# A change to a kernel

A Trainium2 kernel in Tile. Each change is traced through the code before it is run; then its result is given, and at the end why.

## The inputs

From the reference program:

~~~python
D_MODEL = 1024
BATCH = 1
SEQ = 2048
DEPTH = 2
DEC_BATCH = 8
DEC_SEQ = 4
PAST_LEN = 4096
PAGE_SIZE = 128
N_A_LAYERS = DEPTH // 2
N_B_LAYERS = DEPTH - N_A_LAYERS
EXPAND = 2
BRANCH_WIDTH = EXPAND * D_MODEL
A_HEADS = 4
A_KEY_WIDTH = D_MODEL // 2
A_HEAD_DK = A_KEY_WIDTH // A_HEADS
A_HEAD_DV = BRANCH_WIDTH // A_HEADS
A_GATE_RANK = 16
A_GATE_NORMALIZER = 16.0
A_CHUNK = 64
A_IN_WIDTH = 2 * A_KEY_WIDTH + 2 * BRANCH_WIDTH + A_GATE_RANK
B_HEAD_DIM = 64
B_HEADS = BRANCH_WIDTH // B_HEAD_DIM
B_KV_HEADS = 4
B_GROUP = B_HEADS // B_KV_HEADS
B_KV_WIDTH = B_KV_HEADS * B_HEAD_DIM
B_IN_WIDTH = 2 * BRANCH_WIDTH
WINDOW = 128
SWA_BLOCK = 128
ROPE_THETA = 10000.0
RMS_EPS = 1e-6
kernel_name = 'yoco_gla_swa_sink_decoder_step'
_drawn_inputs = setup_inputs
def setup_inputs(seed: int = 0) -> dict:
    key = jax.random.key(seed)
    ks = jax.random.split(key, 24)
    def nrm(k, shape, scale):
        return jax.random.normal(k, shape, jnp.float32) * scale
    win_buf = min(WINDOW, PAST_LEN)
    return {
        'x_prompt': nrm(ks[0], (BATCH, SEQ, D_MODEL), 1.0),
        'x_sample': nrm(ks[1], (DEC_BATCH, DEC_SEQ, D_MODEL), 1.0),
        'state_gla': nrm(ks[2], (N_A_LAYERS, DEC_BATCH, A_HEADS, A_HEAD_DK, A_HEAD_DV), 0.5),
        'cache_swa_k': nrm(ks[3], (DEC_BATCH, win_buf, B_KV_HEADS, B_HEAD_DIM), 1.0),
        'cache_swa_v': nrm(ks[4], (DEC_BATCH, win_buf, B_KV_HEADS, B_HEAD_DIM), 1.0),
        'a_norm': 1.0 + nrm(ks[5], (N_A_LAYERS, D_MODEL), 0.02),
        'a_w_in': nrm(ks[6], (N_A_LAYERS, D_MODEL, A_IN_WIDTH), D_MODEL ** -0.5),
        'a_w_gate2': nrm(ks[7], (N_A_LAYERS, A_GATE_RANK, A_KEY_WIDTH), A_GATE_RANK ** -0.5),
        'a_b_gate': nrm(ks[8], (N_A_LAYERS, A_KEY_WIDTH), 0.1),
        'a_out_norm': 1.0 + nrm(ks[9], (N_A_LAYERS, A_HEAD_DV), 0.02),
        'a_w_out': nrm(ks[10], (N_A_LAYERS, BRANCH_WIDTH, D_MODEL), BRANCH_WIDTH ** -0.5),
        'kv_norm': 1.0 + nrm(ks[11], (D_MODEL,), 0.02),
        'w_k': nrm(ks[12], (D_MODEL, B_KV_WIDTH), D_MODEL ** -0.5),
        'w_v': nrm(ks[13], (D_MODEL, B_KV_WIDTH), D_MODEL ** -0.5),
        'k_norm': 1.0 + nrm(ks[14], (B_HEAD_DIM,), 0.02),
        'b_norm': 1.0 + nrm(ks[15], (N_B_LAYERS, D_MODEL), 0.02),
        'b_w_in': nrm(ks[16], (N_B_LAYERS, D_MODEL, B_IN_WIDTH), D_MODEL ** -0.5),
        'b_q_norm': 1.0 + nrm(ks[17], (N_B_LAYERS, B_HEAD_DIM), 0.02),
        'b_sinks': nrm(ks[18], (N_B_LAYERS, B_HEADS), 0.5),
        'b_w_out': nrm(ks[19], (N_B_LAYERS, BRANCH_WIDTH, D_MODEL), BRANCH_WIDTH ** -0.5),
    }
def setup_inputs(seed=0):
    import zlib
    import numpy as np
    out = dict(_drawn_inputs(seed))
    spreads = {}
    factors = {'a_out_norm': 5.524,
     'kv_norm': 2.755,
     'k_norm': 2.936,
     'b_norm': 8.0,
     'b_q_norm': 8.0,
     'b_sinks': 58.857}
    for name, (base, spread) in spreads.items():
        noise = np.random.default_rng([zlib.crc32(name.encode()), seed]).standard_normal(out[name].shape)
        drawn = base * np.exp(spread * noise) if base else spread * noise
        out[name] = __import__('jax').numpy.asarray(drawn.astype(out[name].dtype))
    for name, factor in factors.items():
        out[name] = (out[name] * factor).astype(out[name].dtype)
    return out
~~~

## The kernel

This version passes the check below. Parts that the changes do not touch are left out, as marked.

~~~python
from contextlib import ExitStack
import numpy as np
import concourse.bass as bass
import concourse.tile as tile
from concourse import mybir
from concourse.masks import make_identity
F32 = mybir.dt.float32
F16 = mybir.dt.float16
BF16 = mybir.dt.bfloat16
U8 = mybir.dt.uint8
AF = mybir.ActivationFunctionType
ALU = mybir.AluOpType
AX = mybir.AxisListType
PSUM = bass.MemoryType.PSUM
DRAM = bass.MemoryType.DRAM
P = 128
D = 1024
SEQ = 2048
NCH = SEQ // P
NBL = 4
KT = D // P
AH, DK, DV = 4, 128, 512
RANK = 16
HD = 64
NKV = 4
GRP = 8
NS, TS = 8, 4
# ... lines 28 to 34 left out
SW = 1024.0
# ... lines 36 to 38 left out
SOG = 16.0
OSC = 1.0 / (SOG * SW)
# ... lines 41 to 43 left out
NW = 12
# ... lines 45 to 49 left out
PR = (1, 4, 2, 0)
class Ctx:
    pass
def build(tc, i, o):
    nc = tc.nc
    ctx = ExitStack()
    with ctx:
        cp = ctx.enter_context(tc.tile_pool(name="cp", bufs=1))
        sb = ctx.enter_context(tc.tile_pool(name="sb", bufs=2))
        ps = ctx.enter_context(tc.tile_pool(name="ps", bufs=1, space=PSUM))
        dr = ctx.enter_context(tc.tile_pool(name="dr", bufs=1, space=DRAM))
        _body(tc, nc, cp, sb, ps, dr, i, o)
def _body(tc, nc, cp, sb, ps, dr, i, o):
    uniq = [0]
    def nm(s):
        uniq[0] += 1
        return f"{s}_{uniq[0]}"
    def T(tag, shape, dt, bufs=None):
        return sb.tile(shape, dt, tag=tag, name=nm(tag), **({} if bufs is None else {"bufs": bufs}))
    def PT(tag, shape, dt=F32, bufs=1):
        return ps.tile(shape, dt, tag=tag, name=nm(tag), bufs=bufs)
# ... lines 71 to 73 left out
    def order(x):
        if pin[0] and pin[1] is not None:
# ... lines 76 to 82 left out
    def later(dst, src, q=nc.sync):
        tc.keep_in_program_order(q.dma_start(dst, src))
# ... lines 85 to 103 left out
    def gain(t, src, load):
        load(t, src.rearrange("(k p) -> p k", p=P))
        dve.tensor_scalar(t, t, SW, None, ALU.mult)
    gs_a, gs_kv, gs_b = (C(n, [P, KT], F32) for n in ("gsa", "gskv", "gsb"))
    gs_o = C("gso", [P, 4], F32)
    gain(gs_a, i["a_norm"][0], nc.scalar.dma_start)
    kvS = C("kvS", [SMP, 2, NKV, HD], F32)
    hsd = dr.tile([SMP, D], F32, tag="hsd", name="hsd")
# ... lines 112 to 117 stand in the diff
        done = 0
        for n, f in enumerate(main):
            f()
            upto = len(fill) * (n + 1) // len(main)
            for g in fill[done:upto]:
                g()
            done = upto
        for g in fill[done:]:
            g()
    def run(steps):
        for f in steps:
            f()
    def mix(a, b):
        out = []
        weave([lambda f=f: out.append(f) for f in a], [lambda f=f: out.append(f) for f in b])
        return out
    def behind(steps, n):
# ... lines 135 to 137 left out
        return [lambda f=f: one(f) for f in steps]
    def rsqrt(ss, n, a, b, k=1, r=None):
        m = T("rs_m", [P, 8], F32, 4)
        r = T("rs_r", [P, 8], F32, 6) if r is None else r
        pool.tensor_scalar(m[:n, :k], ss, a, b, ALU.mult, ALU.add)
        pool.tensor_tensor(r[:n, :k], m[:n, :k], mhalf[:n, :k], ALU.pow)
        return r
    def split(dst, src, sc=None, eng=dve):
        hi, lo = dst
        if sc is None:
# ... lines 148 to 152 left out
    class Unit:
# ... lines 154 to 156 left out
        def steps(self):
            if self.pre is not None:
                return [self.fetch]
            return [lambda half=half: self.load(half) for half in range(2)]
        def convert(self, half, dst):
# ... lines 162 to 164 left out
            for n, (off, w, src) in enumerate(self.parts):
                if self.groups:
                    g, z = self.groups, len(self.parts)
                    to = raw.rearrange("p (g z d) -> p z g d", z=z, g=g)[:, n]
                    nc.sync.dma_start(to, src[half * P : (half + 1) * P].rearrange("p (g d) -> p g d", g=g))
                    continue
                nc.sync.dma_start(
                    raw.rearrange("p (k c) -> p k c", c=ncol)[:, :, off : off + w],
                    src[half * nk * P : (half + 1) * nk * P].rearrange("(k p) c -> p k c", p=P),
                )
            if gs is None:
                split((dst(0), dst(1)), raw, SW)
                return
            for n in range(nk):
                d = slice(n * ncol, (n + 1) * ncol)
                k = self.kts[half * nk + n]
                split((dst(0)[:, d], dst(1)[:, d]), raw[:, d], gs[:, k : k + 1])
        def load(self, half):
            if self.t is None:
                self.t = T("W", [P, 2, 1024], F16, NW)
            self.convert(half, lambda hl: self.t[:, hl, half * 512 : half * 512 + 512])
        def prepare(self):
            uniq[0] += 1
            self.pre = dr.tile([P, 2, 1024], F16, tag=f"pre{uniq[0]}", name=f"pre{uniq[0]}")
            def one(half):
                t = T("pst", [P, 2, 512], F16, 2)
                self.convert(half, lambda hl: t[:, hl])
                nc.gpsimd.dma_start(self.pre[:, :, half * 512 : half * 512 + 512], t)
            return behind([lambda half=half: one(half) for half in range(2)], 200)
        def fetch(self):
            self.t = T("W", [P, 2, 1024], F16, NW)
            nc.sync.dma_start(self.t, self.pre)
        def __call__(self, k, hl, s):
            return self.t.rearrange("p z (k c) -> p z k c", c=self.ncol)[:, hl, k, s]
    ALL = slice(0, None)
    class Cols:
        def __init__(self, w, c0, ncol, gs, ng):
            self.per = 1024 // ncol
            self.units = []
            for u in range(w.shape[0] // P // self.per):
                k0 = u * self.per
                self.units.append(Unit([(0, ncol, w[k0 * P : (k0 + self.per) * P, c0 : c0 + ncol])], ncol, gs, [(k0 + n) % ng for n in range(self.per)]))
        def steps(self):
            return [f for u in self.units for f in u.steps()]
        def prepare(self):
            return [f for u in self.units for f in u.prepare()]
        def __call__(self, kt, hl, s=ALL):
            return self.units[kt // self.per](kt % self.per, hl, s)
        def cols(self, n):
            return [lambda kt, hl, x=x: self(kt, hl, slice(x * P, (x + 1) * P)) for x in range(n)]
    PASSES = ((0, 0), (0, 1), (1, 0))
    def proj_steps(out, lhs, rhs, nk, per=4):
        todo = [(k, n, a, b) for k in range(nk) for n, (a, b) in enumerate(PASSES)]
        box = []
        def step(part):
            if not box:
                box.append(out())
# ... lines 222 to 228 stand in the diff
        if both:
            junk = T("S", [P, 512], F32, 1)
            dve.tensor_tensor_reduce(junk, xh[1], xh[1], 1.0, 0.0, ALU.mult, ALU.add, ss[:, 1:2])
        else:
            act(junk[:n], xh[1], AF.Square, accum_out=ss[:n, 1:2])
        dve.tensor_tensor(ss[:n, 2:3], ss[:n, 0:1], ss[:n, 1:2], ALU.add)
        r = rsqrt(ss[:n, 2:3], n, 1.0 / D / SU / SU, EPS / SU / SU)
        xt = [T("ogT", [P, D], F16, 2) for _ in range(2)]
        for half in range(2):
            cs = slice(half * 512, half * 512 + 512)
            if both is None:
                pool.tensor_scalar(xh[half], xh[half], r[:n, 0:1], None, ALU.mult)
                split((xt[0][:n, cs], xt[1][:n, cs]), xh[half], eng=pool)
# ... lines 242 to 248 stand in the diff
    nc.scalar.dma_start(wg_raw, i["a_w_in"][0, :, 5120:5136].rearrange("(k p) c -> p k c", p=P))
    wg = T("ogTs", [P, KT, 6 * RANK], F16, 1)
    w2 = T("w2", [6 * RANK, 512], F16, 1)
    gl = T("gl", [6 * RANK, NBL, 512], F16, 1)
    gls = C("gls", [6 * RANK, SMP], F16)
    def split_wg():
        pool.tensor_tensor(wg_raw, wg_raw, gs_a.unsqueeze(2).to_broadcast([P, KT, RANK]), ALU.mult)
        pool.tensor_copy(wg[:, :, :RANK], wg_raw)
# ... lines 257 to 259 left out
    def load_w2():
# ... lines 261 to 264 left out
        lo = slice(2 * RANK, 4 * RANK)
        dve.scalar_tensor_tensor(w2[lo], raw[lo], SW, w2[lo], ALU.mult, ALU.subtract)
    def glow(u, n, dst):
        pg = PT("tr", [P, 512], bufs=2)
        for k in range(KT):
            for b in range(2):
                mm(pg[: 6 * RANK, :n], wg[:, k, :], u[:, k, b, :], start=k == 0 and b == 0, stop=k == KT - 1 and b == 1)
        act(dst, pg[: 6 * RANK, :n], AF.Copy, scale=DESC * SQ)
        lo = slice(4 * RANK, 6 * RANK)
        dve.scalar_tensor_tensor(dst[lo], pg[lo, :n], DESC * SQ, dst[lo], ALU.mult, ALU.subtract)
    def logs(g, h, n, mask, bt):
        pz = PT("tr", [P, 512], bufs=2)
        mm(pz[:, :n], w2[:, h * P : (h + 1) * P], g, start=True, stop=True)
        t = T("E", [P, 512], F32, 2)
# ... lines 279 to 282 left out
        z = T("E", [P, 512], F32, 2)
        dve.tensor_scalar(z[:, :n], pz[:, :n], bgate[:, AH + h : AH + h + 1], 0.0, ALU.add, ALU.min)
        dve.scalar_tensor_tensor(z[:, :n], z[:, :n], sc, t[:, :n], ALU.mult, ALU.subtract)
        dve.tensor_tensor_scan(bt[:, :n], mask, z[:, :n], 0.0, ALU.mult, ALU.add)
    def u_steps(j):
        def chunk(c):
            if j > 0:
                t = T("W", [P, D], F32, NW)
                xh = [t[:, :512], t[:, 512:]]
            else:
                xh = [T("v", [P, 512], F32, 4) if c > 1 else T(tag, [P, 512], F32, 2) for tag in ("st", "sth")]
            for half in range(2):
                nc.sync.dma_start(xh[half], i["x_prompt"][0, j * 512 + c * P : j * 512 + (c + 1) * P, half * 512 : half * 512 + 512])
            norm_T(xh, P, lambda hl: uT[j][:, :, hl, c * P : (c + 1) * P], j == 0)
        return behind([lambda c=c: chunk(c) for c in range(4)], 20 if j > 0 else 0)
    def glow_u(j):
        glow(uT[j], 512, gl[:, j])
    xs_in = i["x_sample"].flatten_outer_dims()
    def us_step():
        t = T("W", [SMP, D], F32, NW)
        nc.sync.dma_start(t, xs_in)
        xh = [t[:, :512], t[:, 512:]]
        norm_T(xh, SMP, lambda hl: uTs[:, :, hl, :])
# ... lines 306 to 308 left out
    def head_weights(h):
# ... lines 310 to 314 left out
        w.q = lambda kt, hl: w.qk[kt // 4](kt % 4, hl, slice(0, P))
        w.k = lambda kt, hl: w.qk[kt // 4](kt % 4, hl, slice(P, 2 * P))
        w.v = Cols(w_in, 1024 + h * DV, 512, gs_a, KT)
        w.g = Cols(w_in, 3072 + h * DV, 512, gs_a, KT)
        return w
    class Blk:
        def __init__(self, h, j, w):
            self.h, self.j, self.w = h, j, w
            self.v, self.sg = {}, {}
        def qk_steps(self):
            out = []
            for w, at in ((self.w.q, "q"), (self.w.k, "k")):
                st, box = proj_steps(lambda: PT("pj", [P, 512], bufs=2), w, lambda k, b: uT[self.j][:, k, b, :], KT)
                def fin(at=at, box=box):
                    t = T(at + "T", [P, 512], F32, 1)
                    act(t, box[0], AF.Copy, scale=DESC * SQ)
                    setattr(self, at, t)
                out += st + [fin]
            def lg():
                self.bt = T("bt", [P, 512], F32, 2)
                logs(gl[:, self.j], self.h, 512, rmask, self.bt)
# ... lines 336 to 338 left out
        def qk_first(self):
            pt = [PT("pj", [P, 512], bufs=2) for _ in range(2)]
            def chunk(c):
                s = slice(c * P, (c + 1) * P)
                for w, t in zip((self.w.q, self.w.k), pt):
                    for k in range(KT):
                        for n, (a, b) in enumerate(PASSES):
                            mm(t[:, s], w(k, a), uT[0][:, k, b, s], start=k == 0 and n == 0, stop=k == KT - 1 and n == 2)
            def fin():
                for at, t in zip("qk", pt):
                    x = T(at + "T", [P, 512], F32, 1)
                    act(x, t, AF.Copy, scale=DESC * SQ)
                    setattr(self, at, x)
                self.bt = T("bt", [P, 512], F32, 2)
                logs(gl[:, 0], self.h, 512, rmask, self.bt)
            return [lambda c=c: chunk(c) for c in range(4)], fin
        def vg_steps(self, c, which_=(0, 1)):
            out = []
            for which in which_:
                w = (self.w.v, self.w.g)[which]
                st, box = proj_steps(lambda: PT("pj", [P, 512], bufs=2), lambda k, a: uT[self.j][:, k, a, c * P : (c + 1) * P], w, KT)
                def fin(which=which, box=box):
                    if which == 0:
                        v = T("v", [P, 2, 512], F16, 4)
                        split((v[:, 0], v[:, 1]), box[0], DESC * SQ)
                        self.v[c] = v
                    else:
                        s = T("sg", [P, 512], F32, 4)
                        act(s, box[0], AF.Tanh, scale=0.5 * DESC)
                        dve.scalar_tensor_tensor(s, s, 1.0, box[0], ALU.add, ALU.mult)
                        self.sg[c] = s
                out += st + [fin]
            return out
        def level_steps(self):
            def diag():
                S = self.S = T("S", [P, 512], F32, 1)
                Sv = S.rearrange("p (c t) -> p c t", t=P)
                E = T("E", [P, 512], F32, 2)
                dve.tensor_tensor(E, self.q, self.k, ALU.mult)
                X = T("X", [P, 2, 512], F16, 2)
# ... lines 379 to 384 left out
            def level(li, m):
                bt, S, qT, kT = self.bt, self.S, self.q, self.k
# ... lines 387 to 389 left out
                E = T("E", [P, 512], F32, 2)
# ... lines 391 to 403 left out
                X = T("X", [P, 2, 512], F16, 2)
# ... lines 405 to 444 left out
        def chunk_steps(self, c):
            s = slice(c * P, (c + 1) * P)
            h, j = self.h, self.j
            first = j == 0 and c == 0
            last = j == NBL - 1 and c == 3
            box = {}
            def kv():
# ... lines 452 to 471 left out
            def upd():
                sn = box["sn"]
                if last:
                    fin = T("E", [P, 512], F32, 2)
# ... lines 476 to 491 left out
    def spill_og(og, dst, h, eng):
        ot = T("ogT", [P, 2, 512], F16, 2)
        split((ot[:, 0], ot[:, 1]), og, eng=eng)
        nc.sync.dma_start(dst[:, :, h * 512 : (h + 1) * 512], ot)
    def sproj_steps(tiles, nk, act_hi_lo):
        box = []
# ... lines 498 to 510 left out
        def total(dst, x0, x1, scale):
            for a in range(x0, x1, 1):
                if a == x0 or a % 8 == 0:
                    b = min(x1, a // 8 * 8 + 8)
                    src = box[a // 8][:, a % 8 : b - a // 8 * 8]
                    d = dst[:, a - x0 : b - x0]
                    act(d, src[:, :, 1], AF.Copy, scale=scale)
                    dve.scalar_tensor_tensor(d, src[:, :, 0], scale, d, ALU.mult, ALU.add)
        return [lambda x=x, w=w: one(x, w) for x, w in enumerate(tiles)], total
    def silu2(g):
        t = T("sq2", [P, 4, SMP], F32, 1)
        act(t, g, AF.Tanh, scale=0.5 * DESC)
        dve.scalar_tensor_tensor(g, t, 1.0, g, ALU.add, ALU.mult)
    ogTs = [None]
    class SampleA:
        def __init__(self, h, w):
            self.h, self.w = h, w
        def proj_steps(self):
            w = self.w
            st, total = sproj_steps([w.q, w.k] + w.v.cols(4) + w.g.cols(4), KT, lambda: uTs)
            def fin():
                self.qkv = T("sqk", [P, 6, SMP], F32, 1)
                total(self.qkv, 0, 6, DESC * SQ)
                self.sg = T("ssg", [P, 4, SMP], F32, 1)
                total(self.sg, 6, 10, 1.0)
                silu2(self.sg)
            if self.h == 0:
                st.append(lambda: glow(uTs, SMP, gls))
            return st + [fin]
        def steps(self):
# ... lines 541 to 548 left out
            def diag():
                if h == 0:
                    ogTs[0] = T("ogTs", [P, 16, 2, SMP], F16, 1)
                bx["bt"] = T("sbt", [P, SMP], F32, 1)
                logs(gls, h, SMP, rms, bx["bt"])
                qs, ks = self.qkv[:, 0, :], self.qkv[:, 1, :]
                S = bx["S"] = T("S", [96, SMP], F32, 1)
                X0 = dup3(T("ssm", [P, 2, 3, SMP], F16, 1), ks)
                X1 = dup3(T("sq2", [P, 2, 3, SMP], F16, 1), qs)
                pd = PT("lev", [P, 512])
                for n, (a, b) in enumerate(PASSES):
                    mm(pd[:96, :SMP], f(X0, a), X1[:, b, 0, :], start=n == 0, stop=n == 2)
                dve.tensor_tensor(S, pd[:96, :SMP], id3, ALU.mult)
            def level(li, m):
                bt, S = bx["bt"], bx["S"]
                qs, ks = self.qkv[:, 0, :], self.qkv[:, 1, :]
                vw = lambda t: vw_(t, m)
                btv = vw(bt)
                ref = btv[:, :, 0, m - 1 : m].to_broadcast([P, SMP // 2 // m, m])
                E = T("k1", [P, SMP], F32, 2)
                Ev = vw(E)
                dve.tensor_tensor(Ev[:, :, 0, :], ref, btv[:, :, 0, :], ALU.subtract)
                dve.tensor_tensor(Ev[:, :, 1, :], btv[:, :, 1, :], ref, ALU.subtract)
                act(E, E, AF.Exp, scale=1.0 / 16)
                dve.tensor_tensor(Ev[:, :, 0, :], Ev[:, :, 0, :], vw(ks)[:, :, 0, :], ALU.mult)
                dve.tensor_tensor(Ev[:, :, 1, :], Ev[:, :, 1, :], vw(qs)[:, :, 1, :], ALU.mult)
                X = dup3(T("ssm", [P, 2, 3, SMP], F16, 1), E)
                pl = PT("lev", [P, 512])
                pv = pl[:96, :16].rearrange("p (B m) -> p B m", m=m)
                for n, (a, b) in enumerate(PASSES):
                    mm(pv, f(X, a), vw(X[:, b, 0, :])[:, :, 1, :], start=n == 0, stop=n == 2)
                dve.copy_predicated(vw(S)[:, :, 1, :], lvs[:, li, :].rearrange("p (B m) -> p B m", m=m), pv)
            def mid():
                bt, S = bx["bt"], bx["S"]
# ... lines 583 to 587 left out
                act(E0, bt, AF.Exp, scale=1.0 / 16)
# ... lines 589 to 596 left out
            def stack():
                bt = bx["bt"]
# ... lines 599 to 601 left out
                dve.tensor_tensor(b3(E1), b3(bt)[:, :, TS - 1 : TS].to_broadcast([P, NS, TS]), b3(bt), ALU.subtract)
# ... lines 603 to 607 left out
                pk = PT("tr", [96, P], bufs=2)
                pv_ = PT("tr", [96, 512], bufs=2)
                z3 = lambda t: t.rearrange("p z t -> p (z t)")
                tp(pk, z3(E3), idf)
                for x in range(4):
                    tp(pv_[:, x * P : (x + 1) * P], z3(vd[:, x]), idf)
                kst = bx["kst"] = T("sV", [96, P], F16, 1)
                act(kst, pk, AF.Copy)
                dve.tensor_tensor(kst[32:64], pk[32:64], kst[32:64], ALU.subtract)
                vst = bx["vst"] = T("ke", [96, 512], F16, NG)
                act(vst, pv_, AF.Copy)
                dve.tensor_tensor(vst[64:96], pv_[64:96], vst[64:96], ALU.subtract)
# ... lines 620 to 629 stand in the diff
                    mm(bx["po"], bx["qm"][:, a, b, :], sh[:, z], start=False, stop=b == NS - 1 and n == 2)
                km = T("skn", [96, P], F16, 2)
                dve.tensor_scalar(km, bx["kst"], bm[:, b : b + 1], None, ALU.mult)
                pkv = PT("kv", [P, 512])
# ... lines 634 to 640 stand in the diff
                ob = T("pst", [SMP, 512], F32, 2)
                ss = T("ss", [P, 3], F32, 4)
                act(ob, po, AF.Square, accum_out=ss[:SMP, 0:1])
                k2 = (2.0 / (DESC * SOG)) ** 2
                r = rsqrt(ss[:SMP, 0:1], SMP, k2 / DV, k2 * EPS * OA * OA * DK)
                dve.tensor_scalar(ob, po, r[:SMP, 0:1], None, ALU.mult)
                pt = PT("tr", [P, 4, SMP], bufs=2)
                for x in range(4):
                    tp(pt[:, x, :], ob[:, x * P : (x + 1) * P], idf[:SMP, :SMP])
                sg = self.sg
                dve.tensor_tensor(sg, pt, sg, ALU.mult)
                split((ogTs[0][:, h * 4 : h * 4 + 4, 0, :], ogTs[0][:, h * 4 : h * 4 + 4, 1, :]), sg)
            return [diag, lambda: level(0, 2), lambda: level(1, 1), mid, stack] + [lambda b=b: seq(b) for b in range(NS)] + [fin]
    def out_w(w, half, gs):
        return Cols(w, half * 512, 512, gs, 4)
    class KV(Cols):
        def __init__(self):
            self.per = 2
            kv = NKV * HD
            rows = [slice(u * 2 * P, (u + 1) * 2 * P) for u in range(KT // 2)]
            self.units = [Unit([(0, kv, i["w_k"][x]), (kv, kv, i["w_v"][x])], 2 * kv, gs_kv, [2 * u, 2 * u + 1], NKV) for u, x in enumerate(rows)]
    kvw = KV()
    class GroupW:
        def __init__(self, g):
            self.kv = [kvw] if g == 0 else []
            self.q = Cols(i["b_w_in"][0], g * 512, 512, gs_b, KT)
            self.g = Cols(i["b_w_in"][0], BW + g * 512, 512, gs_b, KT)
        def steps(self):
            return [f for w in self.kv + [self.q, self.g] for f in w.steps()]
        def prepare(self):
            return [f for w in self.kv + [self.q, self.g] for f in w.prepare()]
    gw = [GroupW(g) for g in range(NKV)]
    wob = [out_w(i["b_w_out"][0], half, None) for half in range(2)]
    prep = [f for w in gw + wob for f in w.prepare()]
    def some(n=2):
        out = prep[:n]
        del prep[:n]
        return out
    def rope_table(n, w, hf):
        H2 = HD // 2
        N2 = NCH // 2
# ... lines 682 to 691 left out
    hw = {0: head_weights(0)}
    cur = Blk(0, 0, hw[0])
    qk_chunk, qk_fin = cur.qk_first()
    first = u_steps(0)
    qkw = [f for u in hw[0].qk for f in u.steps()]
    run([first[0]] + qkw[:2] + [first[1]] + qkw[2:] + first[2:4])
    split_wg()
    run(hw[0].v.steps())
    load_w2()
    bgate = C("bgate", [P, 2 * AH], F32)
    later(bgate[:, :AH], i["a_b_gate"][0].rearrange("(h p) -> p h", p=P))
    dve.tensor_scalar(bgate[:, AH:], bgate[:, :AH], SQ * SW, None, ALU.mult)
    run(qk_chunk + [lambda: glow_u(0), qk_fin])
    u1 = u_steps(1)
    run(u1)
    lvm = T("lvm", [P, 7, 256], U8, 1)
    f = T("pst", [P, 7, 64], F32, 2)
    later(f, i["c_lvl"])
# ... lines 710 to 716 stand in the diff
    samp = None
    sparts = []
    for n, (h, j) in enumerate(blocks):
        nxt = None
        if n + 1 < len(blocks):
            h2, j2 = blocks[n + 1]
            nxt = Blk(h2, j2, hw[h2])
        side = []
        if n == 0:
            side = u_steps(2)
        elif n == 1:
            side = u_steps(3) + [us_step]
        lv = nxt.level_steps() if nxt else []
        last = j == NBL - 1
        late = j == 0 and h > 0
        if n > 0:
            weave(cur.vg_steps(0, (0,) if late else (0, 1)), prev_tail)
        if last:
            samp = SampleA(h, cur.w)
            for f in samp.proj_steps():
                f()
        if nxt:
            for f in nxt.qk_steps():
                f()
        if late:
            weave(cur.vg_steps(0, (1,)), [])
# ... lines 743 to 757 stand in the diff
                    for u in hw[h + 1].qk:
                        for f in u.steps():
                            f()
            sparts = []
        if n == 0:
            gain(gs_o, i["a_out_norm"][0], later)
            gain(gs_kv, i["kv_norm"], later)
            gain(gs_b, i["b_norm"][0], later)
# ... lines 766 to 776 left out
            for x_, g in enumerate((i["b_q_norm"][0], i["k_norm"])):
# ... lines 778 to 806 left out
            psk = PT("tr", [P, NKV], bufs=2)
# ... lines 808 to 810 left out
        prev_tail = cur.chunk_steps(3) + (nxt.decay_steps() if nxt else [])
        if j == NBL - 1:
            sparts = samp.steps()
            prev_tail += sparts[:4]
            del sparts[:4]
            if nxt is None:
                prev_tail += sparts
        cur = nxt
# ... lines 819 to 839 stand in the diff
            t = T("ssg", [P, 4, SMP], F32, 1)
            total(t, 0, 4, OSC)
            pt = PT("tr", [SMP, 512], bufs=2)
            for x in range(4):
# ... lines 844 to 865 stand in the diff
        nc.sync.dma_start(xr, xs_in[:, cs])
        h = T("st", [SMP, 512], F32, 2)
        dve.tensor_tensor(h, pt, xr, ALU.add)
        nc.sync.dma_start(hsd[:, cs], h)
        if half == 1:
# ... lines 871 to 883 stand in the diff
        hs = [sh[0], sh[1], H2]
        eng.tensor_tensor(t1, src, ct.unsqueeze(1).to_broadcast(sh), ALU.mult)
        eng.tensor_tensor(t2[:, :, :H2], src[:, :, H2:], st[:, :H2].unsqueeze(1).to_broadcast(hs), ALU.mult)
        eng.tensor_tensor(t2[:, :, H2:], src[:, :, :H2], st[:, H2:].unsqueeze(1).to_broadcast(hs), ALU.mult)
    h3 = lambda t: t.rearrange("p (h d) -> p h d", d=HD)
    Vall = T("rmask", [P, NV, 2, HD], F16, 1)
    Vt = [Vall[:, n] for n in range(NV)]
    Kd = [dr.tile([P, NKV, 2, P], F16, tag=f"Kd{c}", name=f"Kd{c}") for c in range(NCH)]
    Vd = [dr.tile([P, NKV, 2, HD], F16, tag=f"Vd{c}", name=f"Vd{c}") for c in range(NCH)]
    skvd = dr.tile([P, NKV, SMP], F32, tag="skvd", name="skvd")
# ... lines 894 to 896 left out
    class BBlk:
# ... lines 898 to 900 left out
        def steps(self):
            g, c, w = self.g, self.c, self.w
            u = uT[c // 4]
            ts = slice((c % 4) * P, (c % 4 + 1) * P)
            lhs = lambda k, a: u[:, k, a, ts]
            qst, qb = proj_steps(lambda: PT("pj", [P, 512], bufs=2), lhs, w.q, KT, 2)
            if g == 0:
                kst, kb = proj_steps(lambda: PT("tr", [P, 512], bufs=2), lhs, kvw, KT, 2)
            else:
                kst, kb = [], []
            gst, gb = proj_steps(lambda: PT("tr" if g else "pj", [P, 512], bufs=2), lhs, w.g, KT, 2)
            def q_norm():
                ss = T("ss9", [P, 8], F32, 2)
                sq = T("E", [P, 512], F32, 2)
                act(sq, qb[0], AF.Square)
                dve.tensor_reduce(ss, h3(sq), AX.X, ALU.add)
# ... lines 917 to 922 left out
                pool.tensor_tensor(q1, q1, q2, ALU.add)
            def k_load():
                n = 4 if g == 0 else 2
                self.rt = T("bt", [P, 4, HD], F32, 2)
                nc.sync.dma_start(self.rt[:, :n], rtd[:, c, :n])
            def k_norm():
# ... lines 929 to 932 left out
                jk = T("E", [P, 512], F32, 2)
                act(f3(jk[:, : NKV * HD]), pk, AF.Square)
                dve.tensor_reduce(ssk[:, :NKV], f3(jk[:, : NKV * HD]), AX.X, ALU.add)
# ... lines 936 to 939 left out
                k3 = T("E", [P, 512], F32, 2)
# ... lines 941 to 944 left out
                pool.tensor_tensor(t1, t1, t2, ALU.add)
                if c == NCH - 1:
                    nc.sync.dma_start(o["ckp"][0], t1)
                    vf = T("E", [P, 512], F32, 2)[:, : NKV * HD]
# ... lines 949 to 953 left out
            def k_fetch():
                V = Vt[(g * NCH + c) % NV]
# ... lines 956 to 960 left out
            def gate():
                sg = self.sg = T("sg", [P, 512], F32, 4)
                act(sg, gb[0], AF.Tanh, scale=0.5 * DESC)
                dve.scalar_tensor_tensor(sg, sg, 1.0, gb[0], ALU.add, ALU.mult)
            def q_split():
# ... lines 966 to 968 left out
                Q = self.Q = T("X", [P, GRP, P], F16, 2)
                nc.sync.dma_start(Q, Qs.rearrange("p h a d -> p (h a d)"), transpose=True)
            def both(f, *gs):
# ... lines 972 to 976 left out
            if g == 0:
                head = [both(kst[0], k_load)] + kst[1:-1] + [both(kst[-1], k_norm)] + qst[:KL] + [both(qst[KL], k_fetch)] + qst[KL + 1 : -1]
            else:
                head = [both(qst[0], k_load)] + qst[1:KL] + [both(qst[KL], k_fetch)] + qst[KL + 1 : -1]
            return head + [both(qst[-1], q_norm)] + gst[:QL] + [both(gst[QL], q_split)] + gst[QL + 1 : -1] + [both(gst[-1], gate)]
        def attend_steps(self):
# ... lines 983 to 1036 left out
            def first():
# ... lines 1038 to 1045 left out
    class SampleB:
        def __init__(self, g, w):
            self.g, self.w = g, w
        def proj_steps(self):
            w = self.w
            first = [x for v in w.kv for x in v.cols(NKV)]
            st, total = sproj_steps(w.q.cols(4) + w.g.cols(4) + first, KT, lambda: uTs)
            def fin():
                if first:
                    t = T("sq1", [P, NKV, SMP], F32, 1)
                    total(t, 8, 12, 1.0)
                    nc.sync.dma_start(skvd, t)
                self.qk = T("sqk", [P, 5, SMP], F32, 1)
                nc.sync.dma_start(self.qk[:, 0, :], skvd[:, self.g])
                total(self.qk[:, 1:], 0, 4, 1.0)
                self.sg = T("ssg", [P, 4, SMP], F32, 1)
                total(self.sg, 4, 8, 1.0)
                silu2(self.sg)
            return st + [fin]
        def steps(self):
# ... lines 1066 to 1069 left out
            def norm():
# ... lines 1071 to 1078 left out
                kv = bx["kv"] = T("skv", [N, P], F32, 1)
# ... lines 1080 to 1082 left out
            def square():
                kv, qr = bx["kv"], bx["qr"]
# ... lines 1085 to 1093 left out
            def norm_k():
                kv, rk = bx["kv"], bx["rk"]
# ... lines 1096 to 1104 left out
                split((Vn[:N, 0], Vn[:N, 1]), kv[:, HD:], DESC * VB)
                KK = bx["KK"] = T("sKK", [N, 2, HD], F16, 1)
                split((KK[:, 0], KK[:, 1]), kr, eng=pool)
            def norm_q():
# ... lines 1109 to 1113 left out
                pool.tensor_tensor(q1, q1, q2, ALU.add)
# ... lines 1115 to 1121 left out
            def norm_2():
                Qh, KK = bx["Qh"], bx["KK"]
                pK = PT("tr", [P, N], F16, bufs=2)
# ... lines 1125 to 1127 left out
                pQ = PT("tr", [P, GRP, N], F16, bufs=2)
# ... lines 1129 to 1132 left out
            def norm_3():
                QL = bx["QLs"]
                pL = PT("tr", [HD, GRP, N], F16, bufs=2)
# ... lines 1136 to 1140 left out
            def cache():
                kc = T("st", [P, NS, HD], F32, 2)
                nc.sync.dma_start(kc, i["cache_swa_k"][:, :, g, :].rearrange("b j d -> j b d"))
                vc = T("st", [P, NS, HD], F32, 2)
# ... lines 1145 to 1150 left out
            def cache_2():
                KC = bx["KC"]
                pKc = PT("tr", [P, NS, P], F16, bufs=2)
# ... lines 1154 to 1157 left out
            def att(tq):
# ... lines 1159 to 1161 left out
                pS = PT("o", [P, 160], bufs=2)
# ... lines 1163 to 1167 left out
                bs = slice(tq * 4, tq * 4 + 4)
# ... lines 1169 to 1173 left out
                dve.tensor_tensor_reduce(sm, pS, smask[:, tq, :], 1.0, sk, ALU.add, ALU.max, mx[:, 0:1])
# ... lines 1175 to 1177 left out
                dve.tensor_tensor(mx[:, 2:3], mx[:, 2:3], mx[:, 3:4], ALU.add)
                dve.reciprocal(mx[:, 2:3], mx[:, 2:3])
                dve.tensor_scalar(sm, sm, mx[:, 2:3], None, ALU.mult)
            def att_2(tq):
                sm = bx["sm"]
                pP = PT("tr", [P, 2, P], bufs=2)
# ... lines 1184 to 1194 left out
            def att_3(tq):
                Pc, VC, Vn = bx["Pc"], bx["VC"], bx["Vn"]
                pO = PT("kv", [P, GRP // 2, 4, TS])
                for b4 in range(4):
                    b = tq * 4 + b4
                    for pr in range(2):
                        out = pO[pr * HD : (pr + 1) * HD, :, b4, :]
                        rr = lambda t: t.rearrange("p (x z) t -> p z x t", z=2)[:, pr]
                        for n, (a, z) in enumerate(PASSES):
                            mm(out, VC[:, b, z, :], rr(Pc[:, 0, a, b4]), start=n == 0, stop=False)
                        for n, (a, z) in enumerate(PASSES):
                            mm(out, Vn[:, z, :], rr(Pc[:, 1, a, b4]), start=False, stop=n == 2)
                of = T("skn2", [P, GRP // 2, 16], F32, 1)
                tk = slice(tq * 16, tq * 16 + 16)
# ... lines 1209 to 1220 stand in the diff
        cs = slice(half * 512, half * 512 + 512)
        hr = T("E", [P, 512], F32, 2)
        nc.sync.dma_start(hr, hd[c][:, cs])
        y = T("st", [P, 512], F32, 2)
        dve.scalar_tensor_tensor(y, pp, OSC, hr, ALU.mult, ALU.add)
        nc.sync.dma_start(o["y"][0, c * P : (c + 1) * P, cs], y)
    def b_finish_s(half, pt):
        cs = slice(half * 512, half * 512 + 512)
        hr = T("E", [SMP, 512], F32, 2)
        nc.sync.dma_start(hr, hsd[:, cs])
        y = T("st", [SMP, 512], F32, 2)
        dve.tensor_tensor(y, pt, hr, ALU.add)
        nc.sync.dma_start(o["ys"].flatten_outer_dims()[:, cs], y)
# ... lines 1234 to 1236 left out
    bout = [out_steps(wob[0], 0, ogd2, b_finish, c) for c in range(3)]
    for t in range(-3, NKV * NCH):
        fill = []
        n = t + 3
        if n < NKV * NCH:
            g, c = divmod(n, NCH)
            blk = BBlk(g, c, gw[g], blks[-1] if c else None)
            blks.append(blk)
            fill = blk.steps()
            parts[n] = blk.attend_steps()
            if c == (SMC if g + 1 < NKV else 0):
                sm = SampleB(g, gw[g])
                boundary += [lambda sm=sm: run(sm.proj_steps())] + sm.steps()
        elif n < NKV * NCH + 3:
            fill = bout[n - NKV * NCH][1:]
# ... lines 1252 to 1257 left out
        for x in ORDER:
            if x == "f":
                seen += 1
                upto = len(fill) * seen // nf
                run(fill[done:upto])
                done = upto
            elif lists[x]:
                lists[x].pop(0)()
        if n < NKV * NCH and c == 12:
            run(gw[g + 1].steps() if g + 1 < NKV else wob[0].steps())
        if n in (NKV * NCH - 5, NKV * NCH - 2, NKV * NCH):
            bout[(n - NKV * NCH + 6) // 3][0]()
        if boundary:
            boundary.pop(0)()
    for n, (od, ca) in enumerate((("cks", "cache_swa_k"), ("cvs", "cache_swa_v"))):
        later(o[od][:, : WIN - TS], i[ca][:, TS:])
    pin[0] = False
    run(out_steps(wob[0], 0, ogd2, b_finish, 3))
    for n, od in enumerate(("cks", "cvs")):
        for b in range(NS):
            nc.sync.dma_start(o[od][b, WIN - TS :], kvS[b * TS : (b + 1) * TS, n])
    wo, wo1 = wob
    for c in range(4, NCH):
        run(out_steps(wo, 0, ogd2, b_finish, c))
        if c == 10:
            run(wo1.steps())
    run(out_sample(wo, 0, b_finish_s))
    for c in range(NCH):
        run(out_steps(wo1, 1, ogd2, b_finish, c))
        if c == 8:
            run(out_sample(wo1, 1, b_finish_s))
def consts():
    lv = np.zeros((P, 7, 64), np.float32)
    s = np.arange(P)
    for n, m in enumerate(LEVELS):
        for t in range(64):
            lv[:, n, t] = (s // (2 * m) == t // m) & (s % (2 * m) < m)
    half = HD // 2
    inv = (np.float64(10000.0) ** (-(np.arange(half, dtype=np.float32) / np.float32(half)).astype(np.float64))).astype(np.float32)
# ... lines 1297 to 1300 left out
    rope = tables(np.arange(SEQ)).reshape(2, NCH, P, HD).transpose(0, 2, 1, 3)
# ... lines 1302 to 1309 left out
    for tq in range(2):
        b = tq * 4 + p // 32
        tt = p % TS
        old = np.arange(P)[None, :] >= tt[:, None]
        n = np.arange(SMP)[None, :]
        new = (n // TS == b[:, None]) & (n % TS <= tt[:, None])
# ... lines 1316 to 1361 left out
~~~

## The check

Each version is built for the chip and then run in the instruction-level simulator with its race detector on. The run must end, and the outputs must be finite and agree with the reference within bounds. A version can fail by a data race, a semaphore race, a deadlock, NaN or inf, wrong values, a read of memory that it has not written, or a refusal by the build. The simulator fills memory that was never written with NaN and refuses most reads of bytes that still belong to an earlier tile. Tile gives a tile its slot at its first write; tiles of one tag take their slots in the order in which the code first writes them, while other ready work may be reordered; a deadlock over slots is found when the kernel is built.

## Change 1, to the kernel above

~~~diff
--- before.py
+++ after.py
@@ -112,6 +112,7 @@
     rtd = dr.tile([P, NCH, 4, HD], F32, tag="rtd", name="rtd")
     ogd = [dr.tile([P, 2, BW], F16, tag=f"ogd{c}", name=f"ogd{c}") for c in range(NCH)]
     ogd2 = [dr.tile([P, 2, BW], F16, tag=f"oge{c}", name=f"oge{c}") for c in range(NCH)]
+    ud = [dr.tile([P, 2, D], F16, tag=f"ud{c}", name=f"ud{c}") for c in range(NCH - 4, NCH)]
     hd = [dr.tile([P, D], F32, tag=f"hd{c}", name=f"hd{c}") for c in range(NCH)]
     def weave(main, fill):
         main, fill = list(main), list(fill)
@@ -222,7 +223,7 @@
             for k, n, a, b in part:
                 mm(box[0], lhs(k, a), rhs(k, b), start=k == 0 and n == 0, stop=k == nk - 1 and n == 2)
         return [lambda part=todo[x : x + per]: step(part) for x in range(0, len(todo), per)], box
-    def norm_T(xh, n, dst, both=False):
+    def norm_T(xh, n, dst, both=False, flat=False):
         junk = T("og", [P, 512], BF16, 1)
         ss = T("ss", [P, 3], F32, 4)
         act(junk[:n], xh[0], AF.Square, accum_out=ss[:n, 0:1])
@@ -242,7 +243,10 @@
             else:
                 split((xt[0][:n, cs], xt[1][:n, cs]), xh[half], r[:n, 0:1])
         for hl in range(2):
-            nc.sync.dma_start(dst(hl), xt[hl][:n], transpose=True)
+            if flat:
+                nc.sync.dma_start(dst(hl), xt[hl][:n])
+            else:
+                nc.sync.dma_start(dst(hl), xt[hl][:n], transpose=True)
     uT = [T("uT", [P, KT, 2, 512], F16, 4) for _ in range(NBL)]
     uTs = C("uTs", [P, KT, 2, SMP], F16)
     wg_raw = T("E", [P, KT, RANK], F32, 2)
@@ -620,10 +624,14 @@
                 bx["po"] = PT("o", [SMP, 512], bufs=2)
                 mm(bx["po"], bx["Sh"], vst, start=True, stop=False)
             def seq(b):
-                if b % 2 == 0:
-                    bx["sr"] = T("W", [P, 2, 512], F32, NW)
-                    nc.sync.dma_start(bx["sr"], i["state_gla"][0, b : b + 2, h].rearrange("b p v -> p b v"))
-                sr = bx["sr"][:, b % 2]
+                if h == AH - 1:
+                    sr = T("bt", [P, 512], F32, 2)
+                    nc.sync.dma_start(sr, i["state_gla"][0, b, h])
+                else:
+                    if b % 2 == 0:
+                        bx["sr"] = T("W", [P, 2, 512], F32, NW)
+                        nc.sync.dma_start(bx["sr"], i["state_gla"][0, b : b + 2, h].rearrange("b p v -> p b v"))
+                    sr = bx["sr"][:, b % 2]
                 sh = T("pst", [P, 2, 512], F16, 2)
                 split((sh[:, 0], sh[:, 1]), sr, SST)
                 for n, (a, z) in enumerate(PASSES):
@@ -634,7 +642,9 @@
                 mm(pkv, km, bx["vst"], start=True, stop=True)
                 act(sr, sr, AF.Copy, scale=bx["ebl"][:, b : b + 1])
                 dve.scalar_tensor_tensor(sr, pkv, 1.0 / (SQ * SQ), sr, ALU.mult, ALU.add)
-                if b % 2:
+                if h == AH - 1:
+                    nc.sync.dma_start(o["st_s"][0, b, h], sr)
+                elif b % 2:
                     nc.sync.dma_start(o["st_s"][0, b - 1 : b + 1, h].rearrange("b p v -> p b v"), bx["sr"])
             def fin():
                 po = bx["po"]
@@ -710,7 +720,13 @@
     for li in range(7):
         pool.tensor_copy(lvm[:, li].rearrange("p (c t) -> p c t", t=64), f[:, li].unsqueeze(1).to_broadcast([P, 4, 64]))
     run(hw[0].g.steps())
-    wo = out_w(i["a_w_out"][0], 0, gs_o)
+    wo, wo1 = (out_w(i["a_w_out"][0], half, gs_o) for half in range(2))
+    box_o = {}
+    def wo_aside():
+        box_o["first"] = T("uT", [P, 4, 8, P], F16, 4)
+        t = T("uT", [P, 4, 2, 1024], F16, 4)
+        for u in range(4):
+            wo1.units[u].t = t[:, u]
     blocks = [(h, j) for h in range(AH) for j in range(NBL)]
     weave([f for c in range(4) for f in cur.vg_steps(c, (0,))] + cur.vg_steps(0, (1,)), cur.level_steps() + cur.decay_steps())
     prev_tail = []
@@ -743,15 +759,20 @@
         if last:
             ch = [cur.chunk_steps(c) for c in range(3)]
             weave([f for c in range(1, 4) for f in cur.vg_steps(c, (0,))], ch[0] + lv[:3] + ch[1][:3] + lv[3:5] + ch[2][:3])
-            run(hw[h + 1].v.steps() if h + 1 < AH else wo.steps()[:8])
+            run(hw[h + 1].v.steps() if h + 1 < AH else wo.steps()[4:])
             for c in range(1, 4):
                 weave(cur.vg_steps(c, (1,)), (ch[c - 1][3:] if c > 1 else []) + lv[3 + c * 2 : 5 + c * 2])
             for f in ch[2][3:]:
                 f()
-            run(hw[h + 1].g.steps() if h + 1 < AH else wo.steps()[8:])
+            run(hw[h + 1].g.steps() if h + 1 < AH else wo1.steps()[8:])
         else:
             for c in range(3):
-                more = side[c * 2 : c * 2 + 2] if n < 2 else some(PR[j])
+                if n == len(blocks) - 2:
+                    if c == 0:
+                        wo_aside()
+                    more = (wo1.steps()[:8] + wo.steps()[:4])[c * 4 : c * 4 + 4]
+                else:
+                    more = side[c * 2 : c * 2 + 2] if n < 2 else some(PR[j])
                 weave(cur.vg_steps(c + 1, (0, 1) if n else (1,)), mix(cur.chunk_steps(c) + lv[(0,3,6)[c]:(3,6,8)[c]], sparts[(0,3,7)[c]:(3,7,99)[c]]) + more)
                 if j == NBL - 2 and h + 1 < AH and c == 0:
                     hw[h + 1] = head_weights(h + 1)
@@ -819,21 +840,41 @@
     def out_steps(wo, half, ogs, finish, c):
         ot = []
         def load():
-            if ogs is ogd2:
-                t = T("uT", [P, 4, 8, P], F16, 4)
-            elif half == 0 and c == 0:
-                tt = [T("W", [P, 2, 8, P], F16, NW) for _ in range(2)]
-                t = None
+            t = T("uT", [P, 4, 8, P], F16, 4)
             for q in range(4):
-                if ogs is ogd2:
-                    ot.append(t[:, q])
-                elif half == 0 and c == 0:
-                    ot.append(tt[q // 2][:, q % 2])
-                else:
-                    ot.append(T(("sg", "v")[c % 2], [P, 8, P], F16, 4))
+                ot.append(t[:, q])
                 nc.sync.dma_start(ot[q], ogs[c][:, q % 2, q // 2 * D : q // 2 * D + D], transpose=True)
         st, box = proj_steps(lambda: PT("pj", [P, 512], bufs=2), lambda k, a: ot[k // 8 * 2 + a][:, k % 8, :], wo, 16)
         return [load] + st + [lambda: finish(half, c, box[0])]
+    def a_out(c):
+        ot, hs = [], []
+        def load():
+            for q in range(4):
+                ot.append(box_o["first"][:, q] if c == 0 else T(("sg", "v")[c % 2], [P, 8, P], F16, 4))
+                nc.sync.dma_start(ot[q], ogd[c][:, q % 2, q // 2 * D : q // 2 * D + D], transpose=True)
+        def fin(half, pp):
+            cs = slice(half * 512, half * 512 + 512)
+            xr = T("X", [P, 512], F32, 2)
+            nc.sync.dma_start(xr, i["x_prompt"][0, c * P : (c + 1) * P, cs])
+            h = T(("E", "st")[half], [P, 512], F32, 2)
+            dve.scalar_tensor_tensor(h, pp, OSC, xr, ALU.mult, ALU.add)
+            nc.sync.dma_start(hd[c][:, cs], h)
+            hs.append(h)
+            if half == 0:
+                return
+            cc = c % 4
+            if c >= NCH - 4:
+                norm_T(hs, P, lambda hl: ud[cc][:, hl], flat=True)
+                return
+            if cc == 0:
+                uT[c // 4] = T("uT", [P, KT, 2, 512], F16, 4)
+            u = uT[c // 4]
+            norm_T(hs, P, lambda hl: u[:, :, hl, cc * P : (cc + 1) * P])
+        out = []
+        for half, w in enumerate((wo, wo1)):
+            st, box = proj_steps(lambda: PT("pj", [P, 512], bufs=2), lambda k, a: ot[k // 8 * 2 + a][:, k % 8, :], w, 16)
+            out.append(st + [lambda half=half, box=box: fin(half, box[0])])
+        return load, out
     def out_sample(wo, half, finish_s):
         st, total = sproj_steps(wo.cols(4), 16, lambda: ogTs[0])
         def fin():
@@ -844,22 +885,6 @@
                 tp(pt[:, x * P : (x + 1) * P], t[:, x, :], idf)
             finish_s(half, pt)
         return st + [fin]
-    def a_finish(half, c, pp):
-        cs = slice(half * 512, half * 512 + 512)
-        rows = slice(c * P, (c + 1) * P)
-        xr = T("X", [P, 512], F32, 2)
-        nc.sync.dma_start(xr, i["x_prompt"][0, rows, cs])
-        h = T("st", [P, 512], F32, 2)
-        dve.scalar_tensor_tensor(h, pp, OSC, xr, ALU.mult, ALU.add)
-        nc.sync.dma_start(hd[c][:, cs], h)
-        if half == 1:
-            h0 = T("E", [P, 512], F32, 2)
-            nc.sync.dma_start(h0, hd[c][:, :512])
-            cc = c % 4
-            if cc == 0:
-                uT[c // 4] = T("uT", [P, KT, 2, 512], F16, 4)
-            u = uT[c // 4]
-            norm_T((h0, h), P, lambda hl: u[:, :, hl, cc * P : (cc + 1) * P])
     def a_finish_s(half, pt):
         cs = slice(half * 512, half * 512 + 512)
         xr = T("X", [SMP, 512], F32, 2)
@@ -871,13 +896,20 @@
             h0 = T("E", [SMP, 512], F32, 2)
             nc.sync.dma_start(h0, hsd[:, :512])
             norm_T((h0, h), SMP, lambda hl: uTs[:, :, hl, :])
-    weave(prev_tail, [f for c in range(7) for f in out_steps(wo, 0, ogd, a_finish, c)])
-    wo1 = out_w(i["a_w_out"][0], 1, gs_o)
-    for c in range(7, NCH):
-        weave(out_steps(wo, 0, ogd, a_finish, c), some() if c > 3 else [])
-        if c == 12:
-            run(out_sample(wo, 0, a_finish_s))
-            run(wo1.steps())
+    aout = [a_out(c) for c in range(NCH)]
+    tail = NCH - 2
+    lead = 4
+    aout[0][0]()
+    todo = []
+    for c in range(lead):
+        todo += [aout[c + 1][0]] + aout[c][1][0] + aout[c][1][1]
+    weave(prev_tail, todo)
+    for c in range(lead, tail):
+        aout[c + 1][0]()
+        weave(aout[c][1][0] + aout[c][1][1], some(5))
+        if c == 7:
+            for half, w in enumerate((wo, wo1)):
+                run(out_sample(w, half, a_finish_s))
     def rope_mul(eng, t1, t2, src, ct, st):
         H2 = HD // 2
         sh = list(src.shape)
@@ -1209,12 +1241,15 @@
                 dve.scalar_tensor_tensor(of, pO.rearrange("p x b t -> p x (b t)"), 2.0**-20, self.sg[:, :, tk], ALU.mult, ALU.mult)
                 split((smo[0][:, g * 4 : g * 4 + 4, 0, tk], smo[0][:, g * 4 : g * 4 + 4, 1, tk]), of)
             return [norm, square, norm_k, norm_q, split_q, norm_2, norm_3, cache, cache_2] + [lambda tq=tq, f=f: f(tq) for tq in range(2) for f in (att, att_2, att_3)]
-    for c in range(NCH):
-        weave(out_steps(wo1, 1, ogd, a_finish, c), some())
-        if c == 8:
-            run(gw[0].steps())
-        if c == 10:
-            run(out_sample(wo1, 1, a_finish_s))
+    aout[NCH - 1][0]()
+    weave(aout[tail][1][0] + aout[tail + 1][1][0], some(99))
+    run(gw[0].kv[0].steps() + gw[0].q.steps())
+    weave(aout[tail][1][1] + aout[tail + 1][1][1], [])
+    run(gw[0].g.steps())
+    uT[NBL - 1] = T("uT", [P, KT, 2, 512], F16, 4)
+    for c in range(4):
+        for hl in range(2):
+            nc.sync.dma_start(uT[NBL - 1][:, :, hl, c * P : (c + 1) * P], ud[c][:, hl], transpose=True)
     pin[0] = True
     ORDER = "AffffffffBfAfffffffAfffAfBffff"
     def b_finish(half, c, pp):
~~~

### Trace

1. Hunks in order.
 - `ud`: four DRAM tiles [128, 2, 1024] F16.
 - `norm_T`: a `flat` flag; a plain DMA replaces the transposing one.
 - `seq`: for h == 3, `sr` moves from tag W to tag bt (2 slots), one batch at a time.
 - `wo, wo1` are built together; `wo_aside` makes two tiles of tag uT (4 slots).
 - Block loop: at n == 14 the weights of `wo1` and `wo` load instead of `some(PR[j])`; the loads at n == 15 change.
 - `out_steps` loses its other branches; `a_out` is new; `a_finish` goes.
 - The phase between A and B: `lead`, `tail`, `some(5)`, then an ending that loads `gw[0]` in two parts and refills `uT[3]` from `ud`.

2. Are all weight halves loaded once? `out_w` gives 2048/128/2 = 8 units per half, two steps each, so 16 steps. At n == 14: `wo1.steps()[:8] + wo.steps()[:4]`, cut in fours for c = 0, 1, 2: `wo1` units 0-3 and `wo` units 0-1. At n == 15: `wo.steps()[4:]` is units 2-7 and `wo1.steps()[8:]` is units 4-7. Complete, none twice. `gs_o` is written at n == 0.

3. Do they fit the 12 slots of W? Head 3 holds qk 2 + v 4 + g 4 = 10. The other two slots served `sr` of head 2, whose `sparts` run at n == 12. So at n == 14 units 0-1 of `wo` take those two. At n == 15 the last reads of qk (`samp.proj_steps`) and of v (chunks 1-3) come before `wo.steps()[4:]`: 6 slots for 6 units. The g readers end before `wo1.steps()[8:]`: 4 for 4. That makes exactly 12, which explains why `sr` of head 3 left W. No W tile is made again until `gw[0]`.

4. Is the aside tile legal for `Unit`? `t` is [P, 4, 2, 1024] F16, 16 KiB per partition, equal to [P, KT, 2, 512] F16. `t[:, u]` is [P, 2, 1024], and `load` skips `T("W"...)` because `self.t` is not None. `__call__` rearranges z and (k c) alike. The units are set before the load lambdas run.

5. Run the four uT slots by hand, by first write. `t` is first written at n == 14; old `uT[0]` was last read by block 12. `first` is first written by `aout[0][0]()` after the loop; old `uT[1]` ended with block 13. New `uT[0]` (c = 0) takes old `uT[2]`, new `uT[1]` (c = 4) old `uT[3]`. New `uT[2]` (c = 8) needs a fifth tile: `first` is released after both halves of c = 0. Chunks 12-15 go to `ud`, so no slot is needed while `t` still serves `wo1`. The final `uT[NBL - 1]` takes the slot of `t`, whose last reader, `aout[tail + 1][1][1]`, precedes it in code. No cycle there.

6. Who writes `ud` before the read? `cc = c % 4` for c = 12..15 gives 0..3, and `ud[cc][:, hl]` gets [128, 1024] from `xt[hl][:n]`, both F16, so no cast on the sync queue. 12 and 13 run in the loop, 14 and 15 in the closing weaves; the reads follow. Same-queue issue order alone would not make this safe: the DMA page of the Trainium skill says a DMA reading what an earlier one wrote must wait for its completion. `ud` is made by `dr.tile`, so the dependency is tracked and the wait generated. The transpose out has 2-byte elements, 128 rows, an SBUF destination, the layout `norm_T` itself used. All transposes shown use `nc.sync`, one stream.

7. Are chunk loads all made? `aout[0][0]()`, then the lead loop loads 1-4, the loop c = 4..13 loads 5-14, then `aout[NCH - 1][0]()`. Each is used by both halves. `ogd[0..4]` belong to blocks j = 0 and 1 of head 3, finished before. `ogd[15]` comes from chunk 3 in `prev_tail`, which precedes its load.

8. Can the early v loads lock? `aout[1][0]` is first in `todo` and needs four v slots, one of which holds `v[3]` of block 15 until chunk 3 reads it. It waits for that release; `todo` for c = 0 reads only `first` and does not need v. Chunk 3 needs nothing made by `aout[1]` unless a shared tag is held. `ogT`, `X` and `pj` tiles of c = 0 are freed by c = 0 itself. sg for c = 2 is loaded at index 27 of 108 and likewise waits only on block 15.

9. E is held across halves: `h = T(("E", "st")[half]...)` keeps an E slot from half 0 to the norm in half 1. `logs` in the sample's `diag` holds two E tiles at once. If `diag` falls between, `z` waits until the norm frees E. That norm needs pj, X, st, og, ss, rs_m, rs_r and ogT, for c = 0 also a uT tile, but no E and nothing of `diag`, so it completes. For chunk 3, `fin = T("E"...)` is one tile and fits the second slot. Some chunk lines are left out, so their further use of E and st rests unseen.

10. At the end, halves 0 of chunks 14 and 15 both hold E: two of two. Between them stand `some(99)` and fetches into W. Could prep steps run there and want E? Units: 12 + 3·8 + 16 = 52, so 104 steps. Pulled in blocks: 6 at n = 2, 21 each for heads 1 and 2, 3 + 12 for head 3, in all 63. With the 8 `rope_table` steps that stand in front of them in `prep`, 49 remain; ten calls of `some(5)` cover 50. `some(99)` is empty, and every `pre` is written before any `fetch`. The halves 1 take st for `h`, two slots.

11. Do the `gw[0]` fetches fit? kv 4 + q 4 = 8 into the 8 slots of `wo`, whose last read is half 0 of chunk 15; `out_sample` with both halves ran at c == 7. Then `g` 4 into the 4 W units of `wo1` after half 1. It matches.

12. Values of the norm: `hs` holds the same sums that were reloaded from `hd`. With `both` False, `norm_T` only reads `xh`, and the `hd` DMA only reads. `xr` has its own X tile. The sample's `h` path is unchanged, and `ogTs` is finished inside `prev_tail` before c == 7. `uTs` had its last reader of phase A in block 15.

13. `sr` in bt: [P, 512] F32 as the `Blk` tiles of the tag; each batch is loaded, scaled, added and stored from its own tile. Both slots held Blk tiles of blocks 14 and 15; their last readers, the level and decay steps, come before `seq`. Store `o["st_s"][0, b, h]` is written once per b.

14. Names: `a_out` binds `wo, wo1` at construction, before `wo, wo1 = wob`. `a_finish` has no caller left, and the remaining calls of `out_steps` pass `ogd2`.

15. Weighing: no fault was found. The riskiest new access is the transposing read of `ud`, closed by its being a tracked tile of `dr`; next is E held across halves, closed by half 1 needing no E. The remaining risk is a slot cycle through left-out chunk lines. The forecast is a pass.

Verdict before the run: it passes the check (chance of passing: 80 in 100).

### Result

The version passed the check. It also gave the right result on a Trainium2 chip.

## Why change 1 passed

A near version produced NaN or inf:

~~~text
NonfiniteError: pre37_187 has 131072 nan elements, 50%
~~~

From that version to this one:

~~~diff
--- before.py
+++ after.py
@@ -768,9 +768,10 @@
         else:
             for c in range(3):
-                more = side[c * 2 : c * 2 + 2] if n < 2 else some(PR[j])
                 if n == len(blocks) - 2:
                     if c == 0:
                         wo_aside()
                     more = (wo1.steps()[:8] + wo.steps()[:4])[c * 4 : c * 4 + 4]
+                else:
+                    more = side[c * 2 : c * 2 + 2] if n < 2 else some(PR[j])
                 weave(cur.vg_steps(c + 1, (0, 1) if n else (1,)), mix(cur.chunk_steps(c) + lv[(0,3,6)[c]:(3,6,8)[c]], sparts[(0,3,7)[c]:(3,7,99)[c]]) + more)
                 if j == NBL - 2 and h + 1 < AH and c == 0:
~~~

The easiest place to break was the shared list `prep`. `some` does `out = prep[:n]` and `del prep[:n]`, so merely calling it uses steps up, whether or not the result is woven in. In the passing version the `else:` before `more = side[...] if n < 2 else some(PR[j])` keeps block 14 from calling it.

The near version called `some(PR[j])` first and then overwrote `more`. Block 14 has j = 2 and `PR[2]` is 2, so three trips removed six steps that never ran. Earlier blocks had taken 6 + 21 + 21 + 15 = 63 steps, an odd number. With two steps per unit, the six discarded steps are one second half, two whole units and one first half.

A `pre` tile has 128 · 2 · 1024 = 262144 elements, and the message's 131072 NaN are exactly one half, as for a unit cut in two. `fetch` later reads the whole tile. The message does not name the access; that read is the likely place. Which cut unit is `pre37_187` is pinned by the printed lines: the one in `gw[2]`, which is fetched before the one in `gw[3]`.

The deciding rule comes from the code (`del prep[:n]`) and from the check: memory never written holds NaN.

The trace in hindsight. The forecast was right. Step 10 decided it: 52 units give 104 steps, the 8 `rope_table` steps stand in front of them, 63 are pulled in the blocks with none at block 14, and 49 remain for ten calls of `some(5)`. That is the count the near version upsets, though the step did not name the `else:` that keeps block 14 out. 

Step 9 rested partly on left-out chunk lines for E and st; the pass settles that no slot cycle arises there, since a deadlock over slots is found when the kernel is built. The right result on a chip is also reported for this version. The near version on a chip: not run.

To carry over. When a change replaces one source of fill work in some trips of a loop, check whether the old expression is still evaluated there: a helper that deletes from a shared list loses those steps even if its result is dropped. Count the steps taken against the units that are later fetched.
